# A change to a kernel

A Trainium2 kernel in raw Bass for eight cores. Each change is traced through the code before it is run; then its result is given, and at the end why.

## The inputs

From the reference program:

~~~python
D_MODEL = 1024
BATCH = 4
SEQ = 4096
DEPTH = 1
PLE_DIM = 256
HEAD_DIM = 64
DILATED_CFG = ((128, 1), (512, 4), (2048, 16))
N_GROUPS = 3
HEADS_PER_GROUP = 8
ATT_HEADS = N_GROUPS * HEADS_PER_GROUP
ATT_QKV = ATT_HEADS * HEAD_DIM
ATT_OUT = HEADS_PER_GROUP * HEAD_DIM
ROT_DIM = HEAD_DIM // 4
ROPE_THETA = 500000.0
GLA_HEADS = 4
GLA_DK = 128
GLA_DV = 256
GLA_KEY = GLA_HEADS * GLA_DK
GLA_VAL = GLA_HEADS * GLA_DV
GLA_GATE_RANK = 16
GLA_TAU = 16.0
GLA_CHUNK = 64
EPS = 1e-6
IN_SPLITS = (ATT_QKV, ATT_QKV, ATT_QKV, ATT_OUT,
             GLA_KEY, GLA_KEY, GLA_VAL, GLA_GATE_RANK, GLA_VAL,
             D_MODEL, D_MODEL)
IN_COLS = sum(IN_SPLITS)
def setup_inputs(seed: int = 0) -> dict:
    key = jax.random.key(seed)
    ks = jax.random.split(key, 18)
    f32 = jnp.float32
    def nrm(k, shape, fan_in):
        return jax.random.normal(k, shape, f32) * (fan_in ** -0.5)
    def gain(k, shape):
        return 1.0 + 0.1 * jax.random.normal(k, shape, f32)
    return {
        "x": jax.random.normal(ks[0], (BATCH, SEQ, D_MODEL), f32),
        "p": jax.random.normal(ks[1], (DEPTH, BATCH, SEQ, PLE_DIM), f32),
        "positions": jnp.broadcast_to(jnp.arange(SEQ, dtype=jnp.int32), (BATCH, SEQ)),
        "norm_g": gain(ks[2], (DEPTH, D_MODEL)),
        "w_in": nrm(ks[3], (DEPTH, D_MODEL, IN_COLS), D_MODEL),
        "qk_norm_q": gain(ks[4], (DEPTH, HEAD_DIM)),
        "qk_norm_k": gain(ks[5], (DEPTH, HEAD_DIM)),
        "gla_gate_w2": nrm(ks[6], (DEPTH, GLA_GATE_RANK, GLA_KEY), GLA_GATE_RANK),
        "gla_gate_b": 0.1 * jax.random.normal(ks[7], (DEPTH, GLA_KEY), f32),
        "gla_norm_g": gain(ks[8], (DEPTH, GLA_DV)),
        "w_att_proj": nrm(ks[9], (DEPTH, ATT_OUT, D_MODEL), ATT_OUT),
        "w_gla_proj": nrm(ks[10], (DEPTH, GLA_VAL, D_MODEL), GLA_VAL),
        "w_out": nrm(ks[11], (DEPTH, D_MODEL, D_MODEL), D_MODEL),
        "ple_norm_g": gain(ks[12], (DEPTH, D_MODEL)),
        "w_ple_gate": nrm(ks[13], (DEPTH, D_MODEL, D_MODEL), D_MODEL),
        "w_ple": nrm(ks[14], (DEPTH, PLE_DIM, D_MODEL), PLE_DIM),
    }
~~~

## The kernel

This version passes the check below. Parts that the changes do not touch are left out, as marked.

~~~python
import numpy as np
import ml_dtypes
import concourse.bass as bass
import concourse.mybir as mybir
from concourse.bass_utils import run_bass_kernel_spmd
F32 = mybir.dt.float32
BF16 = mybir.dt.bfloat16
I32 = mybir.dt.int32
AF = mybir.ActivationFunctionType
ALU = mybir.AluOpType
AX = mybir.AxisListType
NPBF = ml_dtypes.bfloat16
D = 1024
T = 2048
NT = T // 128
EPS = 1e-6
C_QA, C_KA, C_VA, C_ZA, C_QG, C_KG, C_VG, C_GLR, C_ZG, C_GA, C_GB = (
# ... lines 18 to 37 left out
        self.d, self.gidx, self.r, self.B, self.halo = d, gidx, r, B, halo
        self.n = n
        self.m = m
        self.L0 = r + d * 128 * B
        self.J = B - 16 // d
        self.kt, self.vt, self.qt = tile, tile + 1, tile + 2
        self.prev_halo = False
def _schedule():
    blocks, NB = _blocks()
    groups, n, m, tile = [], 0, 0, 0
    for gidx, (d, gi) in enumerate(GROUPS):
        lst = []
        for (r, B, halo, bid) in blocks[d]:
# ... lines 51 to 59 left out
GRP, NB = _schedule()
ALLB = [b for g in GRP for b in g]
NTILE = ALLB[-1].qt + 1
OWN_THROUGH = [sum(1 for b in ALLB[:i + 1] if not b.halo) for i in range(NB)]
FREED_BY = {}
for _b in ALLB:
    FREED_BY[_b.kt] = ("k_free", _b.n + 1)
    FREED_BY[_b.vt] = ("v_free", _b.n + 1)
    if not _b.halo:
        FREED_BY[_b.qt] = ("q_free", _b.m + 1)
# ... lines 70 to 78 left out
def group_columns(g):
    if g < 2:
        gi = GROUPS[g + 1][1]
# ... lines 82 to 87 stand in the diff
        self.count = 0
        self.dram(nc)
        self.sbuf()
        self.banks = [nc.alloc_psum_tensor("bank%d" % i, [128, 512], F32).ap() for i in range(8)]
        self.bankb = [b.bitcast(BF16) for b in self.banks]
# ... lines 93 to 95 left out
        self.xs = din("xs", [4096, D], F32)
# ... lines 97 to 99 left out
        self.cbf_d = din("cbf", [128, 13 * 128], BF16)
        self.trif_d = din("trif", [128, 128], F32)
        self.ng_d = din("ng", [128, D], F32)
        self.png_d = din("png", [128, D], F32)
        self.gq_d = din("gqb", [128, 64], F32)
        self.gk_d = din("gkb", [128, 64], F32)
        self.gqk_d = din("gqk", [128, 2], F32)
        self.gn_d = din("gnb", [128, 256], F32)
        self.w2_d = din("w2aug", [32, 512], F32)
# ... lines 109 to 118 left out
    def alloc(self, name, shape, dt):
        nbytes = int(np.prod(shape[1:])) * (4 if dt in (F32, I32) else 2)
        off = (self.top + 63) // 64 * 64
        self.top = off + nbytes
        assert self.top <= 229344, ("SBUF overflow", self.top)
        self.count += 1
        return self.nc.alloc_sbuf_tensor_at("%s_%d" % (name, self.count), list(shape), dt, offset=off).ap()
    def ring(self, name, n, shape, dt):
        return [self.alloc(name, shape, dt) for _ in range(n)]
    def sbuf(self):
        self.top = 16512
        self.cbf = self.alloc("cbf", [128, 13 * 128], BF16)
# ... lines 131 to 135 left out
        self.trif = self.alloc("trif", [128, 128], F32)
        self.gqb = self.alloc("gqb", [128, 64], F32)
        self.gkb = self.alloc("gkb", [128, 64], F32)
        self.gnb = self.alloc("gnb", [128, 256], F32)
        self.w2aug = self.alloc("w2aug", [32, 512], F32)
        self.gqk = self.alloc("gqk", [128, 2], F32)
        self.gprod = self.alloc("gprod", [128, 1], F32)
        end = self.top
        self.top = dead
        self.pTb = [self.alloc("pTb", [128, T], BF16)]
        assert self.top <= end
        self.top = end
# ... lines 148 to 152 left out
        self.wbuf = self.ring("wbuf", 2, [128, 8, 1536], BF16)
# ... lines 154 to 162 left out
        self.top = base
# ... lines 164 to 179 left out
    def sbuf_gla(self, tables, base):
# ... lines 181 to 184 left out
        self.ktT = [second[:, 8192 + k * 512:8192 + (k + 1) * 512] for k in range(8)]
        self.Wvg = self.uaT.rearrange("p c t -> p (c t)").rearrange("p (c n) -> p c n", c=8)
        self.top = tables
        self.xg = [first[:, k * 1024:(k + 1) * 1024] for k in range(12)] + self.ring("xg", 4, [128, D], BF16)
        self.xt = self.ring("xt", 2, [128, D], F32)
        assert self.top <= base
        self.top = base
        self.ef = self.ring("ef", 2, [128, 512], F32)
# ... lines 193 to 195 left out
        self.ktk4 = self.ring("ktk", 2, [128, 4, 4, 128], BF16)
        self.Wgl = self.alloc("Wgl", [128, 8, 16], BF16)
# ... lines 198 to 204 stand in the diff
        am = self.alloc("am", [128, 2, 512], BF16)
        ubst = self.alloc("ubst", [128, 2, 8, 128], BF16)
# ... lines 207 to 213 stand in the diff
        self.vg = [vg[:, k] for k in range(2)]
# ... lines 215 to 221 stand in the diff
        self.kd4 = [x.rearrange("p (i f) -> p i f", f=512) for x in flats]
        self.kd = [[k[:, i] for i in range(4)] for k in self.kd4]
        self.xt += [ubst.rearrange("p a c t -> p (a c t)").bitcast(F32), self.U.rearrange("p h e -> p (h e)")]
        self.top = self.xbase + 24576
# ... lines 226 to 229 left out
        self.angr = self.ring("angr", 2, [128, NB, 8], F32)
        self.kf = self.alloc("kf", [128, NB, 8], F32)
        self.sinT = self.alloc("sinT", [128, NB, 8], F32)
# ... lines 233 to 240 stand in the diff
    def sbuf_merge(self, base, limit):
        self.Wzg = self.wbuf[1][:, :, 0:1024]
        self.Wza = self.wbuf[1][:, :, 1024:1536]
        self.ubT = self.hTh.rearrange("p c t -> p (c t)").rearrange("p (j c t) -> p j c t", c=8, t=128)
        self.top = base
# ... lines 246 to 251 stand in the diff
        self.top = limit
        self.yT = self.alloc("yT", [128, 8, T], BF16)
# ... lines 254 to 259 left out
    def sbuf_final(self, base, limit):
        first = self.hTo.rearrange("p c t -> p (c t)").bitcast(F32)
        second = self.hTh.rearrange("p c t -> p (c t)").bitcast(F32)
        self.x1 = [(first if J < 8 else second)[:, (J % 8) * 1024:(J % 8 + 1) * 1024] for J in range(NT)]
        third = self.uaT.rearrange("p c t -> p (c t)")
        self.top = base
# ... lines 266 to 284 stand in the diff
    "gtab", "rot", "tr", "kT", "qT", "scores", "ex", "pv", "pvA_out", "pvB_out", "rl", "uab", "ua_tr", "ua", "gprod",
# ... lines 286 to 294 left out
def sp_program(nc, m, s):
# ... lines 296 to 325 stand in the diff
    sp.dma_start(out=m.invt, in_=m.invf).then_inc(s["pos_in"], 16)
def sp_attention(nc, m, s):
    sp = nc.sync
    last = GRP[2][0]
    for i, a, b, c, e in iterations():
# ... lines 331 to 347 left out
        if c is not None and c.d != 1:
            sp.wait_ge(s["pvA_out"], c.m + 1)
            sp.wait_ge(s["pvB_out"], c.m + 1)
            row0 = (512 * c.J + c.r) if c.d == 4 else c.r
            sp.dma_start(out=m.scr[c.d][row0:row0 + 127 * c.d + 1:c.d, :],
                         in_=m.ost[c.m % 3].rearrange("p b e -> p (b e)")).then_inc(s["st_out%d" % (c.m % 3)], 16)
# ... lines 354 to 361 stand in the diff
            sp.wait_ge(s["x1"], 2 * (J - 2))
        sp.dma_start(out=m.xt5[J % 3], in_=m.xs[T + J * 128:T + (J + 1) * 128, :]).then_inc(s["xr_in%d" % (J % 3)], 16)
def pe_program(nc, m, s):
# ... lines 365 to 367 left out
    pe_merge(nc, m, s)
# ... lines 369 to 389 stand in the diff
            pe.wait_ge(s["kT"], b.n)
        if b.m >= 1:
            pe.wait_ge(s["qT"], b.m)
        if b.d == 1 and b.J >= 3:
            pe.wait_ge(s["ua"], b.J - 2)
        pe.wait_ge(s["rot"], b.n + 1)
        for w in range(1 if b.halo else 2):
            flat = m.kqn[b.n % 3][:, w].rearrange("p h e -> p (h e)")
            for c in range(4):
                t = pe.transpose(out=pvw[:, w, c, :], in_=flat[:, c * 128:(c + 1) * 128], identity=m.ident)
        t.then_inc(s["tr"], 1)
# ... lines 401 to 435 left out
        J = b.J
# ... lines 437 to 447 left out
        bank = m.banks[6 + st]
# ... lines 449 to 461 left out
    def gla_last():
        pe.wait_ge(s["ubb"], 64)
        pe.wait_ge(s["vg"], 32)
        pe.wait_ge(s["U"], 60)
        uv = m.bankb[3].rearrange("p (c t) -> p c t", t=128)
        for c in range(8):
            t = pe.transpose(out=uv[:, c, :], in_=m.ubb[1][:, c * 128:(c + 1) * 128], identity=m.ident)
        t.then_inc(s["ub_ps"], 1)
    for i, a, b, c, e in iterations():
        if i == 2:
            pe.wait_ge(s["ubT"], 16)
        if i == 3:
            pe.wait_ge(s["v_one"], 7)
            pe.wait_ge(s["am"], 16)
        if i in GROUP_START[1:3]:
            pe.wait_ge(s["w2_in%d" % (GROUP_START.index(i) - 1)], 96)
        if c is not None:
# ... lines 479 to 486 stand in the diff
            if c.d == 1:
                others(c, 0)
# ... lines 489 to 505 stand in the diff
                pe.wait_ge(s["k_free"], NB)
                pe.wait_ge(s["v_free"], NB)
                pe.wait_ge(s["q_free"], 48)
            z_product(nc, m, s, i - NB)
def unit_tokens(m, u):
    src, b = (m.hTh, 3 - u // 4) if u < 16 else (m.hTo, (u - 16) // 4)
    return [src[:, c, b * 512:(b + 1) * 512] for c in range(8)]
def unit_tile(u):
# ... lines 514 to 525 stand in the diff
    def gate_rows(g, bank):
        if g >= 6:
            pe.wait_ge(s["ktT"], 4 * g)
        hT_wait(pe, s, min(4 * g + 4, 32))
        hs = unit_tokens(m, 4 * g)
        for c in range(8):
            mm = pe.matmul(bank[0:16, :], lhsT=m.Wgl[:, c, :], rhs=hs[c], start=(c == 0), stop=(c == 7))
# ... lines 533 to 540 left out
        pe.matmul(m.banks[0], lhsT=m.w2aug[:, h * 128:(h + 1) * 128], rhs=m.glr, start=True, stop=True).then_inc(
            s["lgt_ps"], 1)
    def k_proj(u):
        h = u % 4
        bank = m.banks[(1, 3)[u % 2] if u < 16 else 1]
        if u >= 17:
            pe.wait_ge(s["ktT"], u)
        elif u >= 2:
            pe.wait_ge(s["ktT"], u - 1)
        if u >= 20 and u % 4 == 0:
            pe.wait_ge(s["glr"], u // 4 + 1)
        if u == 0:
            pe.wait_ge(s["wk_in"], 64)
        hs = unit_tokens(m, u)
        for c in range(8):
            mm = pe.matmul(bank, lhsT=m.Wkg[:, c, h * 128:(h + 1) * 128], rhs=hs[c], start=(c == 0), stop=(c == 7))
        mm.then_inc(s["k_ps"], 1)
    def q_proj(u):
        h = u % 4
        bank = m.banks[3 if u < 20 else 0]
# ... lines 561 to 568 left out
        for c in range(8):
            mm = pe.matmul(bank, lhsT=m.Wqg[:, c, h * 128:(h + 1) * 128], rhs=hs[c], start=(c == 0), stop=(c == 7))
        mm.then_inc(s["q_ps"], 1)
    def k_transposes(u):
        bank = (2, 5)[u % 2] if u < 16 else 2
        tv = m.bankb[bank][:, 0:512].rearrange("p (i t) -> p i t", t=128)
        pe.wait_ge(s["ktT"], u + 1)
        if u >= 17:
# ... lines 577 to 582 stand in the diff
        t.then_inc(s["kt_ps"], 1)
# ... lines 584 to 589 stand in the diff
            it, i = 3 - k // 4, k % 4
            mm = pe.matmul(m.banks[6 + c % 2], lhsT=m.xg[k][:, c * 128:(c + 1) * 128], rhs=m.kd[it][i],
                           start=(k == 0), stop=(k == 15))
        mm.then_inc(s["gt_ps"], 1)
    def halo_state(c):
# ... lines 595 to 597 left out
        for h in range(4):
            mm = pe.matmul(m.banks[4 + h // 2][:, (h % 2) * 256:(h % 2 + 1) * 256], lhsT=m.GT[c % 2][:, h * 128:(h + 1) * 128],
# ... lines 600 to 636 left out
    def outputs(j):
# ... lines 638 to 640 left out
        for hp in range(2):
# ... lines 642 to 645 left out
            for hh in range(2):
# ... lines 647 to 653 left out
                mm = pe.matmul(reg, lhsT=m.am[j % 2][:, h, :], rhs=m.vg[j % 2][:, h * 256:(h + 1) * 256],
                               start=False, stop=True)
            mm.then_inc(s["o_ps"], 1)
# ... lines 657 to 685 stand in the diff
        if x >= 1:
            logits(u)
        if x == 0:
# ... lines 689 to 698 stand in the diff
            k_transposes(u - 1)
    halo_state(7)
    k_transposes(19)
    for j in range(16):
# ... lines 703 to 711 left out
        if j < 12:
            logits(u)
# ... lines 714 to 719 stand in the diff
        if j >= 1:
            out_transposes(j - 1)
Z_TILES = [(tg, which, fc) for tg in range(4) for which, n in (("g", 8), ("a", 4)) for fc in range(n)]
def z_product(nc, m, s, k):
    pe = nc.tensor
    tg, which, fc = Z_TILES[k]
    W = m.Wzg if which == "g" else m.Wza
    if k >= 8:
        pe.wait_ge(s["sz"], k - 7)
    for c in range(8):
        mm = pe.matmul(m.banks[k % 8], lhsT=W[:, c, fc * 128:(fc + 1) * 128],
                       rhs=m.hTo[:, c, tg * 512:(tg + 1) * 512], start=(c == 0), stop=(c == 7))
    mm.then_inc(s["z_ps"], 1)
def pe_z(nc, m, s):
# ... lines 734 to 737 left out
    for k in range(3, 48):
# ... lines 739 to 747 stand in the diff
            pe.wait_ge(s["m_in%d" % (fc % 3)], 64 * (fc // 3 + 1))
        B = [m.banks[(4 * it + k) % 8] for k in range(4)]
# ... lines 750 to 766 left out
def pe_final(nc, m, s):
# ... lines 768 to 770 left out
    def out_proj(J):
        for half in range(2):
            if J >= 2:
                pe.wait_ge(s["x1"], 2 * (J - 2) + half + 1)
            for c in range(8):
                mm = pe.matmul(m.banks[2 * (J % 2) + half], lhsT=m.yT[:, c, J * 128:(J + 1) * 128],
                               rhs=m.Wo[:, c, half * 512:(half + 1) * 512], start=(c == 0), stop=(c == 7))
            mm.then_inc(s["o_mm"], 1)
    def transposes(J):
        pe.wait_ge(s["xm"], J + 1)
        if J >= 2:
            pe.wait_ge(s["xnT"], J - 1)
        tv = m.bankb[4 + J % 2].rearrange("p (c t) -> p c t", t=128)
        for c in range(8):
            t = pe.transpose(out=tv[:, c, :], in_=m.xn5[J % 2][:, c * 128:(c + 1) * 128], identity=m.ident)
        t.then_inc(s["f_tr"], 1)
    def ple(J):
        for half in range(2):
            if J >= 2:
                pe.wait_ge(s["sg5m"], 2 * (J - 2) + half + 1)
            for c in range(2):
                mm = pe.matmul(m.banks[4 * (J % 2) + half], lhsT=m.pTb[c][:, J * 128:(J + 1) * 128],
                               rhs=m.Wpl[:, c, half * 512:(half + 1) * 512], start=(c == 0), stop=(c == 1))
            mm.then_inc(s["ple_mm"], 1)
    def gate(J):
        pe.wait_ge(s["xnT"], J + 1)
        for half in range(2):
            if J >= 2:
                pe.wait_ge(s["sg5"], 2 * (J - 2) + half + 1)
            for c in range(8):
# ... lines 801 to 814 stand in the diff
    act_gla(nc, m, s)
    act_attention(nc, m, s)
    act_z(nc, m, s)
# ... lines 818 to 827 stand in the diff
            act.wait_ge(s[TILE_DONE[k - 2][0]], TILE_DONE[k - 2][1])
        act.activation(out=m.rs[k % 2], in_=m.ssq[k % 2], func=AF.Ln, bias=EPS).then_inc(s["lnv"], 1)
# ... lines 830 to 837 stand in the diff
        if c is not None:
# ... lines 839 to 845 stand in the diff
                act.wait_ge(s["ssq"], a.n + a.m - 1)
            act.activation(out=m.sqs[(a.n + a.m) % 2], in_=m.banks[a.kt % 3], func=AF.Square, scale=0.125).then_inc(
# ... lines 848 to 867 left out
def act_exp(nc, m, s, c, st):
    act = nc.scalar
    act.wait_ge(s["scores"], 2 * c.m + st + 1)
    for which in range(2):
        e = 4 * c.m + 2 * st + which
        if e >= 4:
            act.wait_ge(s["pv"], e - 3)
# ... lines 875 to 887 stand in the diff
        act.activation(out=col, in_=col, func=AF.Exp, scale=-0.5).then_inc(s["x_rs"], 1)
    def sines():
        for k, dst in enumerate((m.sinT, m.cosT)):
# ... lines 891 to 896 left out
    def gate(u):
        ef = m.ef[u % 2]
        act.wait_ge(s["lgt_ps"], u + 1)
        if u >= 2:
            act.wait_ge(s["ek"], u - 1)
        if u >= 18:
            act.wait_ge(s["qtT"], u - 17)
            act.wait_ge(s["dec"], u - 17)
        act.activation(out=ef, in_=m.banks[0], func=AF.Exp, scale=-1.0).then_inc(s["ef"], 1)
        act.wait_ge(s["ef"], u + 1)
        act.activation(out=ef, in_=ef, func=AF.Ln, bias=1.0).then_inc(s["sp"], 1)
    def decays(u):
        ef, h = m.ef[u % 2], u % 4
# ... lines 910 to 922 left out
        act.wait_ge(s["dec"], u - 15)
        act.activation(out=ef, in_=ef, func=AF.Exp, scale=-1.0 / 16).then_inc(s["eq"], 1)
    def halo_rows(c):
# ... lines 926 to 933 stand in the diff
            act.wait_ge(s["v_ps"], 2 * j + half + 1)
            if j >= 2:
                act.wait_ge(s["kv_ps"], 2 * (j - 1))
# ... lines 937 to 967 left out
    for u in range(16):
        gate(u + 1)
# ... lines 970 to 976 stand in the diff
        if x >= 1:
            gate(u)
# ... lines 979 to 984 stand in the diff
        act.activation(out=m.Sb[1][:, half * 512:(half + 1) * 512], in_=m.banks[4 + half], func=AF.Copy).then_inc(s["sb0"], 1)
    for j in range(16):
# ... lines 987 to 990 left out
        if j < 12:
            gate(u)
# ... lines 993 to 998 stand in the diff
def act_z(nc, m, s):
    act = nc.scalar
    act.wait_ge(s["rot"], NB)
# ... lines 1002 to 1010 left out
    for it in range(32):
# ... lines 1012 to 1016 left out
def act_final(nc, m, s):
# ... lines 1018 to 1020 left out
    def stats(J):
        col = m.ss5[:, J:J + 1]
        act.wait_ge(s["x1"], 2 * J + 2)
        if J >= 1:
            act.wait_ge(s["f_sq"], J)
# ... lines 1026 to 1046 stand in the diff
    dve_z(nc, m, s)
# ... lines 1048 to 1074 left out
def dve_tables(nc, m, s):
    v = nc.vector
    v.tensor_tensor(out=m.gprod, in0=m.gqk[:, 0:1], in1=m.gqk[:, 1:2], op=ALU.mult).then_inc(s["gprod"], 1)
    v.wait_ge(s["table"], 2)
    for w, gain in enumerate((m.gkb, m.gqb)):
        for half in range(2):
            here = slice(8 * half, 8 * half + 8)
            there = slice(8 - 8 * half, 16 - 8 * half)
            v.tensor_tensor(out=m.cosg[:, :, w, here], in0=m.cosT, in1=gain[:, here].unsqueeze(1).to_broadcast([128, NB, 8]),
                            op=ALU.mult)
            x = v.scalar_tensor_tensor(out=m.sing[:, :, w, here], in0=m.sinT, scalar=-1.0 if half == 0 else 1.0,
# ... lines 1086 to 1096 stand in the diff
        v.tensor_copy(out=m.ubst[1], in_=m.bankb[3].rearrange("p (c t) -> p c t", t=128)).then_inc(s["ubT"], 1)
# ... lines 1098 to 1105 left out
        bank = m.banks[tile % 3].rearrange("p (h e) -> p h e", e=64)
# ... lines 1107 to 1134 left out
    def merged(c, st):
        J = c.J
# ... lines 1137 to 1140 left out
        v.reciprocal(out=m.rl[st], in_=b4[:, :, 64]).then_inc(s["rl"], 1)
        v.wait_ge(s["rl"], 2 * J + st + 1)
        if J >= 2:
# ... lines 1144 to 1153 stand in the diff
            pvw = m.bankb[3].rearrange("p (w c t) -> p w c t", w=2, t=128)
# ... lines 1155 to 1179 left out
        if a is not None:
# ... lines 1181 to 1187 stand in the diff
        if c is not None and c.d == 1:
            merged(c, 1)
def dve_gla(nc, m, s):
# ... lines 1191 to 1194 left out
    v.wait_ge(s["g_zero"], 3)
# ... lines 1196 to 1208 stand in the diff
        if u < 16:
            v.tensor_tensor_scan(out=ef, data0=ef, data1=ef, initial=0.0, op0=ALU.add, op1=ALU.max).then_inc(s["cum"], 1)
# ... lines 1211 to 1217 left out
    def keys(u):
        bank = m.banks[(1, 3)[u % 2] if u < 16 else 1]
# ... lines 1220 to 1225 left out
        v.tensor_tensor(out=m.ktT[unit_tile(u)], in0=bank, in1=m.ek[u % 2], op=ALU.mult).then_inc(s["ktT"], 1)
    def queries(u):
        bank = m.banks[3 if u < 20 else 0]
        v.wait_ge(s["q_ps"], u - 15)
# ... lines 1230 to 1235 stand in the diff
    def key_rows(u):
        bank = (2, 5)[u % 2] if u < 16 else 2
        h = u % 4
        tv = m.bankb[bank][:, 0:512].rearrange("p (i t) -> p i t", t=128)
        v.wait_ge(s["kt_ps"], u + 1)
        if u < 16:
            dst = m.kd4[u // 4][:, :, h * 128:(h + 1) * 128]
        else:
            dst = m.ktk4[(u // 4) % 2][:, :, h, :]
        if u >= 24:
            v.wait_ge(s["kv_ps"], 2 * (4 * ((u - 24) // 4) + 4))
        v.tensor_copy(out=dst, in_=tv).then_inc(s["ktk"], 1)
# ... lines 1248 to 1260 left out
                v.tensor_tensor(out=m.U[:, h, :], in0=m.U[:, h, :], in1=kv, op=ALU.add).then_inc(s["U"], 1)
# ... lines 1262 to 1267 left out
    def out_norm(j):
# ... lines 1269 to 1271 left out
        for h in range(4):
            v.scalar_tensor_tensor(out=m.ubb[j % 2][:, h * 256:(h + 1) * 256],
                                   in0=m.banks[6 + h // 2][:, (h % 2) * 256:(h % 2 + 1) * 256],
                                   scalar=m.ss3[:, h:h + 1], in1=m.gnb, op0=ALU.mult, op1=ALU.mult).then_inc(s["ubb"], 1)
    def out_rows(j):
# ... lines 1277 to 1285 stand in the diff
    normalise(3)
    rows(1)
# ... lines 1288 to 1293 left out
    for u in range(16):
        sums(u + 1)
# ... lines 1296 to 1306 stand in the diff
            sums(u)
# ... lines 1308 to 1324 stand in the diff
            out_rows(j - 2)
# ... lines 1326 to 1330 left out
        if j < 12:
            sums(u)
# ... lines 1333 to 1340 stand in the diff
        if j == 13:
# ... lines 1342 to 1350 left out
    for k, (tg, which, fc) in enumerate(Z_TILES):
# ... lines 1352 to 1358 left out
            v.tensor_tensor(out=dst, in0=dst, in1=m.sz[k % 2], op=ALU.mult).then_inc(s["z_out"], 1)
def dve_merge(nc, m, s):
# ... lines 1361 to 1363 left out
    for it in range(32):
        fc, tg = it // 4, it % 4
        B = [m.banks[(4 * it + k) % 8] for k in range(4)]
# ... lines 1367 to 1374 left out
        v.tensor_tensor(out=m.yT[:, fc, tg * 512:(tg + 1) * 512], in0=m.y1[it % 2], in1=m.sg[1], op=ALU.add).then_inc(
            s["yT"], 1)
def dve_final(nc, m, s):
    v = nc.vector
# ... lines 1379 to 1384 stand in the diff
            v.wait_ge(s["o_mm"], 2 * J + half + 1)
# ... lines 1386 to 1400 stand in the diff
# ... lines 1401 to 1403 left out
            v.tensor_tensor(out=sg, in0=m.banks[4 * (J % 2) + half], in1=sg, op=ALU.mult).then_inc(s["sg5m"], 1)
# ... lines 1405 to 1413 left out
def columns(m, c0, c1, col, width):
    return m.w_in[c0 * 128:c1 * 128, col:col + width].rearrange("(c p) n -> p c n", p=128)
# ... lines 1416 to 1421 stand in the diff
        pool.wait_ge(s["k_ps"], 2 * k + 1)
        pool.dma_start(out=m.Wqg[:, 4 * k:4 * k + 4, :], in_=columns(m, 4 * k, 4 * k + 4, C_QG, 512)).then_inc(s["wq_in"], 16)
    for k in range(4):
        pool.wait_ge(s["k_ps"], 2 * k + 5)
        c, col = 4 * (k % 2), 512 * (k // 2)
        pool.dma_start(out=m.Wvg[:, c:c + 4, col:col + 512], in_=columns(m, c, c + 4, C_VG + col, 512)).then_inc(s["wv_in"], 16)
    pool.wait_ge(s["gt_ps"], 8)
    for j in range(16):
        if j < 6:
            pool.wait_ge(s["v_ps"], 2 * j + 2)
            o, col = ((512, C_KA + 1024), (1024, C_VA + 1024), (0, C_QA + 1024))[j // 2]
# ... lines 1433 to 1463 left out
    for fc in range(8):
        if fc >= 3:
            pool.wait_ge(s["y_ps"], 8 * (fc - 2))
        for (nch, off), src in zip(FC_PART, srcs):
# ... lines 1468 to 1486 left out
    for J in range(NT):
# ... lines 1488 to 1509 left out
    cbf = np.concatenate([ident, m_prev, m_cur, m_halo, tri, m_prev, m_cur, m_prev, m_cur,
                          m_halo, m_cur, m_halo, m_cur], axis=1).astype(NPBF)
# ... lines 1512 to 1517 left out
    blocks, NB = _blocks()
# ... lines 1519 to 1521 left out
    w2aug = np.zeros((32, 512), np.float32)
    w2aug[0:16] = gla_gate_w2[0]
    w2aug[16] = gla_gate_b[0]
# ... lines 1525 to 1538 left out
    for core in range(8):
        b, hf = core // 2, core % 2
        cbf, tri = _host_consts(hf)
        xs = np.zeros((4096, D), np.float32)
# ... lines 1543 to 1566 left out
    for core in range(8):
# ... lines 1568 to 1570 left out
~~~

## The check

Each version is built for the chip and then run in the instruction-level simulator with its race detector on. The run must end, and the outputs must be finite and agree with the reference within bounds. A version can fail by a data race, a semaphore race, a deadlock, NaN or inf, wrong values, a read of memory that it has not written, or a refusal by the build. The simulator fills memory that was never written with NaN and refuses most reads of bytes that still belong to an earlier tile.

## Change 1, to the kernel above

~~~diff
--- before.py
+++ after.py
@@ -82,6 +82,14 @@
         return ((0, C_QA + gi * 512), (512, C_KA + gi * 512), (1024, C_VA + gi * 512))
     return ((0, C_ZG), (512, C_ZG + 512), (1024, C_ZA))
 X_ORDER = [j for b in (3, 2, 1, 0) for j in range(4 * b, 4 * b + 4)] + list(range(16, 32))
+X_STEPS = ([[0, 1, 2, 3]] + [[4, 5], [6, 7]] + [[t] for t in range(8, 22)] + [[22, 23], [24, 25], [26, 27], []]
+           + [[28], [29], [30], [31], []])
+def x_slot(t):
+    return t % 4 if t < 28 else t % 2
+X_BEFORE = [max([p for p in range(t) if x_slot(p) == x_slot(t)], default=None) for t in range(32)]
+X_USES = [sum(1 for p in range(t) if x_slot(p) == x_slot(t)) for t in range(32)]
+def x_bank(t):
+    return 6 + t % 2 if t < 22 else 2
 class Memory:
     def __init__(self, nc):
         self.nc = nc
@@ -198,7 +206,7 @@
         self.ngb = self.alloc("ngb", [128, D], F32)
         qt = self.alloc("qtT", [128, 8, 4, 128], BF16)
         self.qtT = [qt[:, k] for k in range(8)]
-        self.xn = [qt[:, 2 * k:2 * k + 2].rearrange("p a i t -> p (a i t)") for k in range(4)]
+        self.xn = [qt[:, 2 * k:2 * k + 2].rearrange("p a i t -> p (a i t)") for k in (2, 3)]
         late = self.alloc("late", [128, 2, 1024], BF16)
         self.U = self.alloc("U", [128, 4, 256], F32)
         vg = self.alloc("vg", [128, 2, 1024], BF16)
@@ -207,7 +215,7 @@
         ubb = self.alloc("ubb", [128, 2, 1024], BF16)
         self.junk3 = self.alloc("junk", [128, 256], BF16)
         self.dec = self.alloc("dec", [128, 4, 16], F32)
-        self.ss1 = self.dec.rearrange("p h j -> p (h j)")[:, 0:32]
+        self.ss1 = self.alloc("ssx", [128, 32], F32)
         self.nr = self.ring("nr", 5, [128, 4], F32)
         self.ss3 = self.alloc("ss", [128, 4], F32)
         self.Sb = [late[:, k] for k in range(2)]
@@ -215,7 +223,6 @@
         self.ubb = [ubb[:, k] for k in range(2)]
         self.GT = [am[:, k] for k in range(2)]
         self.am = [g.rearrange("p (h t) -> p h t", t=128) for g in self.GT]
-        self.junk = am.rearrange("p a n -> p (a n)")
         self.ubst = [ubst[:, k] for k in range(2)]
         self.ktk = [self.ktk4[k // 4][:, k % 4] for k in range(8)]
         flats = [x.rearrange("p a b -> p (a b)") for x in (late, ubb, vg)] + [self.ktk4[1].rearrange("p i h t -> p (i h t)")]
@@ -233,8 +240,9 @@
         self.cosT = self.alloc("cosT", [128, NB, 8], F32)
         assert self.top <= self.xbase + 24576 + 16384
     def xn_of(self, t):
-        j = X_ORDER[t]
-        return self.xg[j] if j < 16 else self.xn[t % 4]
+        if t < 16:
+            return self.xg[X_ORDER[t]]
+        return self.xn[t % 2] if t < 28 else self.xg[12 + t % 4]
     def hT_of(self, t):
         j = X_ORDER[t]
         return (self.hTh if j < 16 else self.hTo)[:, :, (j % 16) * 128:(j % 16 + 1) * 128]
@@ -246,6 +254,7 @@
         self.wfc = self.ring("wfc", 3, [128, 28, 128], BF16)
         self.sg = self.ring("sg", 2, [128, 512], F32)
         self.y1 = self.ring("yb", 2, [128, 512], F32)
+        self.merge_top = self.top
         assert self.top <= limit
         self.top = limit
         self.sz = self.ring("sz", 2, [128, 512], F32)
@@ -266,19 +275,21 @@
         fourth = self.alloc("xnT", [128, 8192], BF16)
         self.xnT = [(third if J < 8 else fourth)[:, (J % 8) * 1024:(J % 8 + 1) * 1024].rearrange("p (c t) -> p c t", t=128)
                     for J in range(NT)]
-        self.xt5 = self.ring("xr", 3, [128, D], F32)
         self.o5 = self.ring("of", 2, [128, D], F32)
         self.xn5 = self.ring("xm", 2, [128, D], BF16)
+        assert self.top <= self.merge_top
+        self.top = self.merge_top
+        self.xt5 = self.ring("xr", 3, [128, D], F32)
+        self.pngb = self.alloc("pngb", [128, D], F32)
         self.junk5 = self.alloc("junk", [128, D], BF16)
         self.ss5 = self.alloc("ss", [128, NT], F32)
-        self.pngb = self.alloc("pngb", [128, D], F32)
         self.sg5 = self.xt5[0:2]
         assert self.top <= limit, (self.top, limit)
     def hsrc(self, L0, n, step, c):
         src, s = (self.hTh, L0) if L0 < T else (self.hTo, L0 - T)
         return src[:, c, s:s + (n - 1) * step + 1:step]
 SIGNALS = (
-    "const_a", "const_b", "pos_in", "x_in0", "x_in1", "x_in2", "x_in3", "wgl_in", "wk_in", "wq_in", "wv_in", "w1_in", "w2_in0", "w2_in1", "w2_in2",
+    "cbf_in", "ngb_in", "w2_in", "const_b", "pos_in", "x_in0", "x_in1", "x_in2", "x_in3", "wgl_in", "wk_in", "wq_in", "wv_in", "w1_in", "w2_in0", "w2_in1", "w2_in2",
     "x_sq", "x_ln", "x_rs", "xn", "x_tr", "hT",
     "posf", "ang", "angstep", "angle", "table",
     "v_one", "k_mm", "v_mm", "q_mm", "k_free", "v_free", "q_free", "sqk", "sqq", "ssq", "lnv", "rs", "rt1", "rt2",
@@ -296,30 +307,26 @@
     sp_gla(nc, m, s)
     sp_attention(nc, m, s)
     sp_final(nc, m, s)
-def unit_tiles(u):
-    return range(4 + 2 * u, min(6 + 2 * u, 32))
 def sp_gla(nc, m, s):
     sp = nc.sync
     def x_load(t):
         j = X_ORDER[t]
-        if t >= 4:
-            sp.wait_ge(s["xn"], t - 3)
-        sp.dma_start(out=m.xt[t % 4], in_=m.xs[j * 128:(j + 1) * 128, :]).then_inc(s["x_in%d" % (t % 4)], 16)
+        if X_BEFORE[t] is not None:
+            sp.wait_ge(s["xn"], X_BEFORE[t] + 1)
+        sp.dma_start(out=m.xt[x_slot(t)], in_=m.xs[j * 128:(j + 1) * 128, :]).then_inc(s["x_in%d" % x_slot(t)], 16)
     x_load(0)
-    sp.dma_start(out=m.cbf, in_=m.cbf_d).then_inc(s["const_a"], 16)
-    sp.dma_start(out=m.ngb, in_=m.ng_d).then_inc(s["const_a"], 16)
     x_load(1)
+    sp.dma_start(out=m.cbf, in_=m.cbf_d).then_inc(s["cbf_in"], 16)
+    sp.dma_start(out=m.ngb, in_=m.ng_d).then_inc(s["ngb_in"], 16)
     x_load(2)
     x_load(3)
-    sp.dma_start(out=m.w2aug, in_=m.w2_d).then_inc(s["const_b"], 16)
-    x_load(4)
-    x_load(5)
-    for dst, src in ((m.trif, m.trif_d), (m.gqb, m.gq_d), (m.gkb, m.gk_d), (m.gqk, m.gqk_d),
-                     (m.gnb, m.gn_d)):
+    sp.dma_start(out=m.w2aug, in_=m.w2_d).then_inc(s["w2_in"], 16)
+    for t in range(4, 8):
+        x_load(t)
+    for dst, src in ((m.trif, m.trif_d), (m.gqb, m.gq_d), (m.gkb, m.gk_d), (m.gqk, m.gqk_d), (m.gnb, m.gn_d)):
         sp.dma_start(out=dst, in_=src).then_inc(s["const_b"], 16)
-    for u in range(13):
-        for t in unit_tiles(u + 1):
-            x_load(t)
+    for t in range(8, 32):
+        x_load(t)
     sp.wait_ge(s["k_ps"], 32)
     sp.wait_ge(s["q_ps"], 16)
     sp.dma_start(out=m.posi, in_=m.posb).then_inc(s["pos_in"], 16)
@@ -354,8 +361,7 @@
 FC_PART = ((4, 0), (8, 4), (8, 12), (8, 20))
 def sp_final(nc, m, s):
     sp = nc.sync
-    sp.wait_ge(s["yT"], 32)
-    sp.wait_ge(s["y_ps"], 64)
+    sp.wait_ge(s["z_ps"], 48)
     sp.dma_start(out=m.pngb, in_=m.png_d).then_inc(s["png_in"], 16)
     for J in range(NT):
         if J >= 3:
@@ -369,21 +375,17 @@
     pe_final(nc, m, s)
 def hT_wait(eng, s, n):
     eng.wait_ge(s["hT"], n)
+def attn_project(nc, m, s, b, tile, col, done):
+    pe = nc.tensor
+    W = m.wbuf[b.gidx % 2][:, :, col:col + 512]
+    if tile >= 3:
+        who, count = FREED_BY[tile - 3]
+        pe.wait_ge(s[who], count)
+    for c in range(8):
+        mm = pe.matmul(m.banks[tile % 3], lhsT=m.hsrc(b.L0, 128, b.d, c), rhs=W[:, c, :], start=(c == 0), stop=(c == 7))
+    mm.then_inc(s[done], 1)
 def pe_attention(nc, m, s):
     pe = nc.tensor
-    pe.wait_ge(s["w1_in"], 96)
-    pe.wait_ge(s["qtT"], 16)
-    pe.wait_ge(s["ef"], 32)
-    pe.wait_ge(s["ktT"], 32)
-    pe.wait_ge(s["ubT"], 15)
-    def project(b, tile, col, done):
-        W = m.wbuf[b.gidx % 2][:, :, col:col + 512]
-        if tile >= 3:
-            who, count = FREED_BY[tile - 3]
-            pe.wait_ge(s[who], count)
-        for c in range(8):
-            mm = pe.matmul(m.banks[tile % 3], lhsT=m.hsrc(b.L0, 128, b.d, c), rhs=W[:, c, :], start=(c == 0), stop=(c == 7))
-        mm.then_inc(s[done], 1)
     def transposes(b):
         pvw = m.bankb[3].rearrange("p (w c t) -> p w c t", w=2, t=128)
         if b.n >= 1:
@@ -479,8 +481,8 @@
             scores(c, 0)
         if b is not None:
             transposes(b)
-        if a is not None:
-            project(a, a.kt, 512, "k_mm")
+        if a is not None and i >= 2:
+            attn_project(nc, m, s, a, a.kt, 512, "k_mm")
         if e is not None:
             out_transposes(e)
         if c is not None:
@@ -489,17 +491,17 @@
             pv(c, 0, 0)
             pv(c, 0, 1)
             scores(c, 1)
-        if a is not None:
-            project(a, a.vt, 1024, "v_mm")
-        if i == 0:
-            gla_last()
+        if a is not None and i >= 1:
+            attn_project(nc, m, s, a, a.vt, 1024, "v_mm")
         if c is not None:
             if c.d == 1:
                 others(c, 1)
             pv(c, 1, 0)
             pv(c, 1, 1)
         if a is not None and not a.halo:
-            project(a, a.qt, 0, "q_mm")
+            attn_project(nc, m, s, a, a.qt, 0, "q_mm")
+        if i == 1:
+            gla_last()
         if NB <= i < NB + 3:
             if i == NB:
                 pe.wait_ge(s["w2_in2"], 96)
@@ -514,12 +516,14 @@
     return (u // 4) % 2 * 4 + u % 4
 def pe_gla(nc, m, s):
     pe = nc.tensor
-    pe.wait_ge(s["const_a"], 32)
+    pe.wait_ge(s["cbf_in"], 16)
     def x_transposes(t):
         pe.wait_ge(s["xn"], t + 1)
-        if t >= 2:
+        if t >= 22:
+            pe.wait_ge(s["hT"], t)
+        elif t >= 2:
             pe.wait_ge(s["hT"], t - 1)
-        pv = m.bankb[6 + t % 2].rearrange("p (c t) -> p c t", t=128)
+        pv = m.bankb[x_bank(t)].rearrange("p (c t) -> p c t", t=128)
         for c in range(8):
             x = pe.transpose(out=pv[:, c, :], in_=m.xn_of(t)[:, c * 128:(c + 1) * 128], identity=m.ident)
         x.then_inc(s["x_tr"], 1)
@@ -577,6 +581,8 @@
             pe.wait_ge(s["ktk"], u)
         elif u >= 2:
             pe.wait_ge(s["ktk"], u - 1)
+        if 16 <= u < 20:
+            pe.wait_ge(s["hT"], min(26 + 2 * (u - 16), 28))
         src = m.ktT[unit_tile(u)]
         for i in range(4):
             t = pe.transpose(out=tv[:, i, :], in_=src[:, i * 128:(i + 1) * 128], identity=m.ident)
@@ -584,6 +590,7 @@
     def halo_rows(c):
         if c == 0:
             pe.wait_ge(s["ktk"], 16)
+            pe.wait_ge(s["hT"], 22)
         if c >= 2:
             pe.wait_ge(s["gt"], c - 1)
         for k in range(16):
@@ -657,29 +664,35 @@
     def out_transposes(j):
         pe.wait_ge(s["ubb"], 4 * j + 4)
         pe.wait_ge(s["ktk"], min(20 + j + 1, 32))
-        if j >= 1:
+        if j < 3:
+            pe.wait_ge(s["hT"], 30 + j)
+        if j == 14:
+            pe.wait_ge(s["vg"], 32)
+            pe.wait_ge(s["U"], 60)
+        elif j >= 1:
             pe.wait_ge(s["ubT"], j)
-        uv = m.bankb[2].rearrange("p (c t) -> p c t", t=128)
+        uv = m.bankb[4 if j == 14 else 2].rearrange("p (c t) -> p c t", t=128)
         for c in range(8):
             t = pe.transpose(out=uv[:, c, :], in_=m.ubb[j % 2][:, c * 128:(c + 1) * 128], identity=m.ident)
         t.then_inc(s["ub_ps"], 1)
-    for t in range(4):
+    for t in X_STEPS[0]:
         x_transposes(t)
     pe.wait_ge(s["wgl_in"], 16)
     gate_rows(0, m.banks[4])
     pe.wait_ge(s["g_zero"], 3)
-    pe.wait_ge(s["const_b"], 96)
+    pe.wait_ge(s["w2_in"], 16)
     logits(0)
+    k_proj(0)
     for u in range(16):
         logits(u + 1)
         if u % 4 == 2:
             if u >= 6:
                 pe.wait_ge(s["glr"], u // 4 + 1)
             gate_rows(u // 4 + 1, m.banks[4])
-        k_proj(u)
         if u >= 1:
+            k_proj(u)
             k_transposes(u - 1)
-        for t in unit_tiles(u):
+        for t in X_STEPS[1 + u]:
             x_transposes(t)
     for x in range(4):
         u = 16 + x
@@ -689,10 +702,15 @@
             k_proj(u)
             k_transposes(15)
         halo_rows(2 * x)
+        if X_STEPS[17 + x]:
+            pe.wait_ge(s["ktk"], 16 + max(0, x - 1))
+            x_transposes(X_STEPS[17 + x][0])
         if x >= 1:
             k_proj(u)
             halo_state(2 * x - 1)
         halo_rows(2 * x + 1)
+        if X_STEPS[17 + x]:
+            x_transposes(X_STEPS[17 + x][1])
         q_proj(u)
         halo_state(2 * x)
         if x >= 1:
@@ -714,6 +732,20 @@
             k_proj(u)
         if j < 15:
             state_sum(j)
+        for t in X_STEPS[21 + j] if j < 4 else ():
+            pe.wait_ge(s["ktk"], 20 + j)
+            x_transposes(t)
+        if j == 13:
+            pe.wait_ge(s["w1_in"], 96)
+            pe.wait_ge(s["qtT"], 16)
+            pe.wait_ge(s["ef"], 32)
+            attn_project(nc, m, s, ALLB[0], ALLB[0].kt, 512, "k_mm")
+        if j == 14:
+            pe.wait_ge(s["ktT"], 32)
+            attn_project(nc, m, s, ALLB[0], ALLB[0].vt, 1024, "v_mm")
+        if j == 15:
+            pe.wait_ge(s["ubT"], 14)
+            attn_project(nc, m, s, ALLB[1], ALLB[1].kt, 512, "k_mm")
         outputs(j)
         if j < 12:
             q_proj(u)
@@ -739,9 +771,11 @@
         z_product(nc, m, s, k)
 def pe_merge(nc, m, s):
     pe = nc.tensor
-    pe.wait_ge(s["z_out"], 48)
     for it in range(32):
         fc, tg = it // 4, it % 4
+        if fc == 0:
+            pe.wait_ge(s["z_out"], 12 * (tg + 1))
+            pe.wait_ge(s["sz"], 44 if it == 0 else 48)
         tok = slice(tg * 512, (tg + 1) * 512)
         wt = m.wfc[fc % 3]
         if tg == 0:
@@ -801,14 +835,18 @@
                 mm = pe.matmul(m.banks[4 * (J % 2) + 2 + half], lhsT=m.xnT[J][:, c, :],
                                rhs=m.Wpg[:, c, half * 512:(half + 1) * 512], start=(c == 0), stop=(c == 7))
             mm.then_inc(s["pg_mm"], 1)
-    for J in range(NT + 2):
-        if J < NT:
-            out_proj(J)
+    for J in range(NT):
+        out_proj(J)
         if J >= 2:
             transposes(J - 2)
+    pe.wait_ge(s["x1"], 30)
+    ple(0)
+    transposes(14)
     pe.wait_ge(s["x1"], 32)
+    gate(0)
+    transposes(15)
     pe.wait_ge(s["xnT"], 16)
-    for J in range(NT):
+    for J in range(1, NT):
         ple(J)
         gate(J)
 def act_program(nc, m, s):
@@ -818,10 +856,9 @@
     act_merge(nc, m, s)
     act_final(nc, m, s)
 def act_attention(nc, m, s):
+    act_turns(nc, m, s, 1, NB + 4)
+def act_turns(nc, m, s, lo, hi):
     act = nc.scalar
-    act.wait_ge(s["kv_ps"], 30)
-    act.wait_ge(s["qtT"], 16)
-    own_before = None
     def inverse_root(k):
         act.wait_ge(s["ssq"], k + 1)
         if k >= 2:
@@ -830,8 +867,13 @@
         act.wait_ge(s["lnv"], k + 1)
         act.activation(out=m.rs[k % 2], in_=m.rs[k % 2], func=AF.Exp, scale=-0.5).then_inc(s["rs"], 1)
     for i, a, b, c, e in iterations():
-        if i == 1:
+        if not lo <= i < hi:
+            continue
+        if i == 0:
+            act.wait_ge(s["kv_ps"], 30)
+            act.wait_ge(s["qtT"], 16)
             act.wait_ge(s["gtab"], 1)
+        own_before = ALLB[i - 1] if 1 <= i <= NB and not ALLB[i - 1].halo else None
         if i == 3:
             act.wait_ge(s["ubT"], 16)
             act.wait_ge(s["u_st1"], 128)
@@ -839,7 +881,6 @@
             act_exp(nc, m, s, c, 0)
         if own_before is not None:
             inverse_root(own_before.n + own_before.m + 1)
-        own_before = a if a is not None and not a.halo else None
         if a is not None:
             act.wait_ge(s["k_mm"], a.n + 1)
             if a.n + a.m >= 2:
@@ -875,13 +916,14 @@
         act.activation(out=m.PT[e % 4], in_=m.banks[4 + which], func=AF.Exp, scale=0.125).then_inc(s["ex"], 1)
 def act_gla(nc, m, s):
     act = nc.scalar
-    act.wait_ge(s["const_a"], 32)
     def stats(t):
         col = m.ss1[:, t:t + 1]
-        act.wait_ge(s["x_in%d" % (t % 4)], 16 * (t // 4 + 1))
-        if t >= 1:
-            act.wait_ge(s["x_sq"], t)
-        act.activation(out=m.junk, in_=m.xt[t % 4], func=AF.Square, accum_out=col).then_inc(s["x_sq"], 1)
+        act.wait_ge(s["x_in%d" % x_slot(t)], 16 * (X_USES[t] + 1))
+        if 18 <= t < 28:
+            act.wait_ge(s["x_tr"], t - 1)
+        elif t >= 28:
+            act.wait_ge(s["gt_ps"], 8)
+        act.activation(out=m.xn_of(t), in_=m.xt[x_slot(t)], func=AF.Square, accum_out=col).then_inc(s["x_sq"], 1)
         act.wait_ge(s["x_sq"], t + 1)
         act.activation(out=col, in_=col, func=AF.Ln, scale=1.0 / D, bias=EPS).then_inc(s["x_ln"], 1)
         act.wait_ge(s["x_ln"], t + 1)
@@ -926,8 +968,6 @@
         act.wait_ge(s["gt_ps"], c + 1)
         if c >= 2:
             act.wait_ge(s["s_ps"], c - 1)
-        else:
-            act.wait_ge(s["x_sq"], 32)
         act.activation(out=m.GT[c % 2], in_=m.banks[6 + c % 2], func=AF.Copy).then_inc(s["gt"], 1)
     def values(j):
         for half in range(2):
@@ -970,7 +1010,7 @@
         if u % 4 == 2:
             gate_rows(u // 4 + 1, m.banks[4])
         decays(u)
-        for t in unit_tiles(u + 1):
+        for t in X_STEPS[2 + u]:
             stats(t)
     for x in range(4):
         u = 16 + x
@@ -979,6 +1019,8 @@
         decays(u)
         halo_rows(2 * x)
         halo_rows(2 * x + 1)
+        for t in X_STEPS[18 + x]:
+            stats(t)
     for half in range(2):
         act.wait_ge(s["s_ps"], 8)
         act.wait_ge(s["u0"], half + 1)
@@ -993,6 +1035,10 @@
             decays(u)
         if j < 15:
             states(j)
+        for t in X_STEPS[22 + j] if j < 4 else ():
+            stats(t)
+        if j == 15:
+            act_turns(nc, m, s, 0, 1)
         norms(j)
         if j == 13:
             sines()
@@ -1026,21 +1072,27 @@
         act.activation(out=m.junk5, in_=m.x1[J], func=AF.Square, accum_out=col).then_inc(s["f_sq"], 1)
         act.wait_ge(s["f_sq"], J + 1)
         act.activation(out=col, in_=col, func=AF.Sqrt, scale=1.0 / D, bias=EPS).then_inc(s["f_root"], 1)
-    for J in range(NT + 2):
-        if J < NT:
-            stats(J)
-        if J >= 2:
-            act.wait_ge(s["f_tr"], J - 1)
-            tv = m.bankb[4 + J % 2].rearrange("p (c t) -> p c t", t=128)
-            act.activation(out=m.xnT[J - 2], in_=tv, func=AF.Copy).then_inc(s["xnT"], 1)
-    act.wait_ge(s["x1"], 32)
-    for J in range(NT):
+    def transposed(J):
+        act.wait_ge(s["f_tr"], J + 1)
+        tv = m.bankb[4 + J % 2].rearrange("p (c t) -> p c t", t=128)
+        act.activation(out=m.xnT[J], in_=tv, func=AF.Copy).then_inc(s["xnT"], 1)
+    def gate(J):
         for half in range(2):
             hc = slice(half * 512, (half + 1) * 512)
             act.wait_ge(s["pg_mm"], 2 * J + half + 1)
             if J >= 2:
                 act.wait_ge(s["of"], 2 * (J - 2) + half + 1)
             act.activation(out=m.sg5[J % 2][:, hc], in_=m.banks[4 * (J % 2) + 2 + half], func=AF.Sigmoid).then_inc(s["sg5"], 1)
+    for J in range(NT):
+        stats(J)
+        if J >= 2:
+            transposed(J - 2)
+    transposed(14)
+    act.wait_ge(s["x1"], 32)
+    gate(0)
+    transposed(15)
+    for J in range(1, NT):
+        gate(J)
 def dve_program(nc, m, s):
     dve_gla(nc, m, s)
     dve_attention(nc, m, s)
@@ -1086,11 +1138,9 @@
                                        in1=gain[:, there].unsqueeze(1).to_broadcast([128, NB, 8]), op0=ALU.mult, op1=ALU.mult)
     x.then_inc(s["gtab"], 1)
 def dve_attention(nc, m, s):
+    dve_turns(nc, m, s, 1, NB + 4)
+def dve_turns(nc, m, s, lo, hi):
     v = nc.vector
-    v.wait_ge(s["gtab"], 1)
-    v.wait_ge(s["gprod"], 1)
-    v.wait_ge(s["kv_ps"], 30)
-    v.wait_ge(s["eq"], 16)
     def gla_last():
         v.wait_ge(s["ub_ps"], 16)
         v.wait_ge(s["u_st1"], 112)
@@ -1144,10 +1194,15 @@
             v.wait_ge(s["ua_tr"], J - 1)
         v.tensor_tensor(out=m.uab[J % 2][:, 4 * st:4 * st + 4, :], in0=b4[:, :, 0:64],
                         in1=m.rl[st].to_broadcast([128, 4, 64]), op=ALU.mult).then_inc(s["uab"], 1)
-    own_before = None
     for i, a, b, c, e in iterations():
-        p = own_before
-        own_before = a if a is not None and not a.halo else None
+        if not lo <= i < hi:
+            continue
+        if i == 0:
+            v.wait_ge(s["gtab"], 1)
+            v.wait_ge(s["gprod"], 1)
+            v.wait_ge(s["kv_ps"], 30)
+            v.wait_ge(s["eq"], 16)
+        p = ALLB[i - 1] if 1 <= i <= NB and not ALLB[i - 1].halo else None
         if p is not None:
             sums(p.n + p.m + 1, "sqq", p.m + 1)
         if b is not None:
@@ -1181,7 +1236,7 @@
             norm_tile(a.n + a.m, a.kt, a.n, 0, "k_free")
             if a.halo:
                 rotary(a)
-        if i == 0:
+        if i == 1:
             gla_last()
         if i == 2:
             v.wait_ge(s["u_st1"], 128)
@@ -1196,13 +1251,11 @@
     v.memset(m.rmask[:, 0:512:128], 0.0).then_inc(s["g_zero"], 1)
     def normalise(t):
         v.wait_ge(s["x_rs"], t + 1)
-        if t >= 20:
-            v.wait_ge(s["x_tr"], t - 3)
-        v.scalar_tensor_tensor(out=m.xn_of(t), in0=m.xt[t % 4], scalar=m.ss1[:, t:t + 1], in1=m.ngb, op0=ALU.mult,
+        v.scalar_tensor_tensor(out=m.xn_of(t), in0=m.xt[x_slot(t)], scalar=m.ss1[:, t:t + 1], in1=m.ngb, op0=ALU.mult,
                                op1=ALU.mult).then_inc(s["xn"], 1)
     def rows(t):
         v.wait_ge(s["x_tr"], t + 1)
-        v.tensor_copy(out=m.hT_of(t), in_=m.bankb[6 + t % 2].rearrange("p (c t) -> p c t", t=128)).then_inc(s["hT"], 1)
+        v.tensor_copy(out=m.hT_of(t), in_=m.bankb[x_bank(t)].rearrange("p (c t) -> p c t", t=128)).then_inc(s["hT"], 1)
     def sums(u):
         ef, h = m.ef[u % 2], u % 4
         v.wait_ge(s["sp"], u + 1)
@@ -1230,6 +1283,8 @@
         v.wait_ge(s["eq"], u - 15)
         if u >= 24:
             v.wait_ge(s["o_ps"], 2 * (4 * ((u - 24) // 4) + 4))
+        if u == 20:
+            v.wait_ge(s["x_tr"], 28)
         v.scalar_tensor_tensor(out=m.qtT[unit_tile(u)], in0=bank.rearrange("p (i t) -> p i t", t=128), scalar=128.0 ** -0.5,
                                in1=m.ef[u % 2].rearrange("p (i t) -> p i t", t=128), op0=ALU.mult, op1=ALU.mult).then_inc(
             s["qtT"], 1)
@@ -1277,9 +1332,9 @@
         v.wait_ge(s["ub_ps"], j + 1)
         if j >= 2:
             v.wait_ge(s["u_st%d" % (j % 2)], 16 * (j // 2))
-        uv = m.bankb[2].rearrange("p (c t) -> p c t", t=128)
+        uv = m.bankb[4 if j == 14 else 2].rearrange("p (c t) -> p c t", t=128)
         v.tensor_copy(out=m.ubst[j % 2], in_=uv).then_inc(s["ubT"], 1)
-    v.wait_ge(s["const_a"], 32)
+    v.wait_ge(s["ngb_in"], 16)
     for t in range(3):
         normalise(t)
     rows(0)
@@ -1296,11 +1351,10 @@
         keys(u)
         if u >= 1:
             key_rows(u - 1)
-        for t in unit_tiles(u):
+        for t in X_STEPS[1 + u]:
             rows(t)
-        for t in unit_tiles(u + 1):
+        for t in X_STEPS[2 + u]:
             normalise(t)
-    v.wait_ge(s["x_tr"], 32)
     for x in range(4):
         u = 16 + x
         if x >= 1:
@@ -1308,17 +1362,23 @@
         if x == 0:
             keys(u)
             key_rows(15)
-        else:
+        for t in X_STEPS[17 + x][:1]:
+            rows(t)
+        if x >= 1:
             keys(u)
+        for t in X_STEPS[17 + x][1:]:
+            rows(t)
         queries(u)
         if x >= 1:
             key_rows(u - 1)
+        for t in X_STEPS[18 + x]:
+            normalise(t)
     key_rows(19)
     for half in range(2):
         v.wait_ge(s["s_ps"], 8)
         v.tensor_copy(out=m.U[:, 2 * half:2 * half + 2, :], in_=m.banks[4 + half].rearrange("p (h e) -> p h e", e=256)).then_inc(
             s["u0"], 1)
-    v.wait_ge(s["const_b"], 96)
+    v.wait_ge(s["const_b"], 80)
     for j in range(16):
         u = 20 + j
         if j >= 2:
@@ -1333,8 +1393,14 @@
             keys(u)
         if j < 15:
             states(j)
+        for t in X_STEPS[21 + j] if j < 4 else ():
+            rows(t)
         if j < 12:
             queries(u)
+        for t in X_STEPS[22 + j] if j < 4 else ():
+            normalise(t)
+        if j == 15:
+            dve_turns(nc, m, s, 0, 1)
         if j == 12:
             dve_positions(nc, m, s)
             dve_angles(nc, m, s, 0)
@@ -1379,6 +1445,15 @@
     v.wait_ge(s["y_ps"], 64)
     v.wait_ge(s["yT"], 32)
     v.wait_ge(s["png_in"], 16)
+    def normed(J):
+        col = m.ss5[:, J:J + 1]
+        v.wait_ge(s["f_root"], J + 1)
+        v.reciprocal(out=col, in_=col).then_inc(s["f_rec"], 1)
+        v.wait_ge(s["f_rec"], J + 1)
+        if J >= 2:
+            v.wait_ge(s["f_tr"], J - 1)
+        v.scalar_tensor_tensor(out=m.xn5[J % 2], in0=m.x1[J], scalar=col, in1=m.pngb, op0=ALU.mult, op1=ALU.mult).then_inc(
+            s["xm"], 1)
     for J in range(NT):
         for half in range(2):
             hc = slice(half * 512, (half + 1) * 512)
@@ -1386,15 +1461,10 @@
             v.wait_ge(s["xr_in%d" % (J % 3)], 16 * (J // 3 + 1))
             v.tensor_tensor(out=m.x1[J][:, hc], in0=m.banks[2 * (J % 2) + half], in1=m.xt5[J % 3][:, hc],
                             op=ALU.add).then_inc(s["x1"], 1)
-        col = m.ss5[:, J:J + 1]
-        v.wait_ge(s["x1"], 2 * J + 2)
-        v.wait_ge(s["f_root"], J + 1)
-        v.reciprocal(out=col, in_=col).then_inc(s["f_rec"], 1)
-        v.wait_ge(s["f_rec"], J + 1)
-        if J >= 2:
-            v.wait_ge(s["f_tr"], J - 1)
-        v.scalar_tensor_tensor(out=m.xn5[J % 2], in0=m.x1[J], scalar=col, in1=m.pngb, op0=ALU.mult, op1=ALU.mult).then_inc(
-            s["xm"], 1)
+        if J >= 1:
+            normed(J - 1)
+    v.wait_ge(s["x1"], 32)
+    normed(15)
     for J in range(NT):
         for half in range(2):
             hc = slice(half * 512, (half + 1) * 512)
@@ -1416,6 +1486,7 @@
 def pool_gla(nc, m, s):
     pool = nc.gpsimd
     pool.dma_start(out=m.Wgl, in_=columns(m, 0, 8, C_GLR, 16)).then_inc(s["wgl_in"], 16)
+    pool.wait_ge(s["x_in1"], 16)
     for k in range(4):
         pool.dma_start(out=m.Wkg[:, 2 * k:2 * k + 2, :], in_=columns(m, 2 * k, 2 * k + 2, C_KG, 512)).then_inc(s["wk_in"], 16)
     for k in range(2):
~~~

### Trace

1. The hunks in order.
   - `X_STEPS`, `x_slot`, `X_BEFORE`, `X_USES`, `x_bank`: the x tiles are spread later. Tiles 22..31 use bank 2; tiles 28..31 use `xt` slots 0 and 1.
   - `xn` has two buffers in `qtT` slots 4..7; `ss1` gets its own 128 bytes; `junk` is dropped; `xn_of` uses `xg[12..15]` for tiles 28..31.
   - Final-stage layout: `xt5` and `pngb` go above `merge_top`.
   - `const_a` is split into `cbf_in`, `ngb_in` and `w2_in`.
   - SP loads are reordered; `sp_final` waits `z_ps` 48.
   - `attn_project`: three projections move into PE's GLA turns 13..15, and `gla_last` moves to i = 1.
   - PE: bank 2 waits in `k_transposes`, `halo_rows`, `out_transposes` and `x_transposes`; output transpose 14 uses bank 4.
   - PE's merge waits move into its loop, and the final PE, ACT and DVE loops are re-sequenced; turn 0 of ACT and DVE attention runs inside j = 15; the pool queue waits `x_in1`.

2. Lists. `X_STEPS[0]` is 0..3, [1] is 4,5, [2] is 6,7, [3]..[16] are 8..21, [17] is 22,23, [18] is 24,25, [19] is 26,27, [20] is empty, [21]..[24] are 28..31 and [25] is empty. Slots: tile 28 follows 24 (`xn` 25), 29 follows 25, 30 follows 28, 31 follows 29. `X_USES[28]` = 7, so `x_in0` must reach 128; tile 30 needs 144. The counts match the loads. The `U` and `ubst` slots end with tiles 27 and 26, normalised by DVE at x = 1, before `u0`.

3. Is the Square output over `xn_of(t)` safe? Tiles 18..27 wait `x_tr >= t-1`, so tile t-2, the previous holder, is transposed. Tile 28 overwrites `xg[12]` after `gt_ps` 8, when all halo rows have been read. `normalise(t)` waits `x_rs` t+1, behind the Square. `queries(20)`, the first writer of `qtT` slot 4, waits `x_tr` 28. Closed.

4. Does that order hang? ACT u = 15, `stats(23)`, needs tile 21, transposed by PE at u = 15 after DVE's `normalise(21)` at u = 14. At x = 0, PE's tiles 22 and 23 feed ACT's `stats(24)` and `stats(25)`, then DVE's normalise, then PE at x = 1. At x = 3, `stats(28)` follows `gt_ps` 8. No cycle in the printed lines.

5. Bank 2 for x = 0..3. Tile 22 waits `ktk` 16 and `hT` 22. `k_transposes(16)` at x = 1 comes after tile 25 and waits `hT` 26. `k_transposes(17)` comes after tile 27 and waits `hT` 28. Tile 26 waits `ktk` 17. Each handover has both directions. `halo_rows(0)` takes bank 6 after `hT` 22, so rows 20 and 21 are read.

6. Bank 2 for j = 0..3. PE j = 0: `x_transposes(28)` waits `ktk` 20 and `hT` 28. Then come `outputs(0)` and `q_proj(20)`, with no output transposes. `k_transposes(20)` needs `ktT` 21, from `k_proj(20)` in j = 0. The printed tail of the loop holds no `k_transposes`, and `out_transposes(0)` at j = 1 waits `ktk` 21. So `k_transposes(20)` should stand in the left-out head of j = 1, before that output transpose.

7. What holds `k_transposes(20)` until DVE's `rows(28)` has read bank 2? Its body waits `ktT` 21 and `ktk` 20. The new wait is `if 16 <= u < 20`, which excludes u = 20. DVE j = 0 runs `keys(20)`, then `states(0)`, then `rows(28)`, then `queries(20)`. So `ktT` 21 is raised before `rows(28)`, and `ktk` 20 comes from `key_rows(19)`, earlier still. Neither reaches `hT` 29.

8. Could another wait imply `hT` 29? `outputs(0)` needs `am`, `vg` and state, and `q_proj(20)` needs bank 0; their wait lines are left out. `logits(21)` would have to follow `queries(20)` on bank 0, but it is printed after the left-out head. A `ubT` wait for the old handover would start only at output tile 0, which is not yet transposed. `hT` 30 in `out_transposes(0)` comes later. From j = 2 on, that wait does cover the handovers: `hT` 30, 31, 32 precede `k_transposes(21..23)`. Only tile 28 is uncovered in print.

9. Consequence: PE may write eight bits of work into bank 2 while VectorE still copies it. The Trainium skill's PSUM page says the hardware neither arbitrates nor stalls two engines on one bank and quadrant; they must be guarded by semaphore. Rows 28 could be overwritten, and the accesses are unordered in any case. "Eight bits of work" is corrected: the write is four 128-column transposes.

10. Early projections. Tile 0 uses bank 0 at j = 13 after `qtT` 16 and `ef` 32. Tile 1 uses bank 1 at j = 14 after `ktT` 32. Tile 2 uses bank 2 at j = 15 after `ubT` 14, past output tile 13. Output 14 in bank 4 waits `vg` 32 and `U` 60. At i = 1 the V projection of tile 3 waits `k_free` 1, raised by turn 0. `i == 2` still waits `ubT` 16. The skipped K and V projections are each issued once.

11. Turn 0 at j = 15 now precedes `out_norm(15)` if that stands in the left-out tail. The attention buffer layout is left out, so whether `kqn` or `sqs` overlay bytes that `outputs(15)` still reads cannot be settled. `gtab` needs `dve_tables` before this point; that call is left out too.

12. Merge: iteration 0 uses banks 0..3, last used by z 40..43, and waits `sz` 44. Iteration 1 waits 48. `z_out` 12(tg+1) covers each token group. `xt5` lies above `merge_top`, clear of `wfc`, `sg` and `y1`.

13. Final: `ple(0)` in banks 0 and 1 waits `x1` 30; `gate(0)` in banks 2 and 3 waits 32. `sg5[0]` is `xt5[0]`, last read for J = 15, and ACT waits `x1` 32. `normed(J)` is ordered by `f_root`. Transposes 14 and 15 wait `xnT` 13 and 14. No cycle. `const_b` 80 is five loads of 16.

14. Weighing: the one handover without a printed guard is bank 2 from `rows(28)` to `k_transposes(20)`. A left-out wait could close it, and turn 0 is a second unseen risk of the same kind. The forecast is a data race on bank 2, with moderate confidence.

Verdict before the run: it fails with a data race (chance of passing: 36 in 100).

### Result

The version failed with a data race.

~~~text
PsumBankConflict: PSUM bank conflict (core 0): PE WRITE(bank2) and the earlier DVE READ(bank2) both use PSUM bank 2, partitions 0-31, and nothing orders them: the earlier instruction is DVE instruction #151 and engine PE is only synchronized with DVE instructions through #150.
Prior Instruction I-13698 : DVE TensorCopy out=[dt.bfloat16@hTo_10_52_set+1536:[[16384, 128], [2048, 8], [1, 128]]] in=[dt.bfloat16@bank2_set:[[1024, 128], [1, 1024]]]  update:S[s_hT]++1
Current Instruction I-1453 :  PE Matmult out=[dt.bfloat16@bank2_set:[[1024, 128], [1, 128]]] in=[dt.bfloat16@cbf_1_43_set:[[1664, 128], [1, 128]], dt.bfloat16@wbuf_14_56_set+10240:[[12288, 128], [1, 128]]] start_tensor_calc=True stop_tensor_calc=True is_transpose=True tile_size=(128, 128) tile_position=(0, 0) 
~~~

## Trying a fix

Step 7. DVE #151 reads bank2 into `hTo+1536`, column block 12, so it is `rows(28)`. PE I-1453 reads `wbuf_14+10240`, which is `ktT[4]`, so it is `k_transposes(20)`. PE is synchronized only through #150; that call must wait for `hT` 29.

~~~diff
--- before.py
+++ after.py
@@ -584,4 +584,6 @@
         if 16 <= u < 20:
             pe.wait_ge(s["hT"], min(26 + 2 * (u - 16), 28))
+        if u == 20:
+            pe.wait_ge(s["hT"], 29)
         src = m.ktT[unit_tile(u)]
         for i in range(4):
~~~

`hT` 29 is raised by `rows(28)`, so PE cannot write bank 2 before that read ends. DVE reaches it from `k_proj(20)`, `state_sum(0)` and `x_transposes(28)`, all earlier on PE, so no cycle appears. Tiles 29 to 31 are covered by `hT` 30 to 32 in `out_transposes`. Turn 0 at j = 15, the early projections and the final layout rest partly on left-out lines and may hide a second fault; passing is likelier than not. Chance of passing: 72 in 100.

The patched version passed the check.

The run confirms that the added wait cures the fault: `hT` 29 is the read's own increment. The wait is issued only in `k_transposes(20)`, holds what PE issues after it as well, and keeps the whole change. Calling `rows(28)` before `keys(20)`, as x = 1 and 2 do with their first tile (x = 3 has none), would likely serve too, since `ktT` 21 would then come after that read, but was not tried. The patched version was not run on a chip.

## Why change 1 failed

The deciding rule, from the Trainium skill's PSUM page and the check's message, is that two engines on one bank and quadrant need semaphore ordering. Before the change x tiles stayed in banks 6 and 7, so no x copy shared a bank with the key transposes. The page says overlap on a chip gives `PSUM_COLLISION` and bad data; PE does `outputs(0)` and `q_proj(20)` in between, so harm is possible rather than certain.

The trace in hindsight. The forecast was right, by the real cause. Steps 6 to 8 decided it.

Step 9's "eight bits of work" is false, as the step itself says: the write is four 128-column transposes.

Step 1 has two slips that do not touch the forecast. The new wait in `halo_rows` guards banks 6 and 7, as step 5 has it, not bank 2. `const_a` was split only into `cbf_in` and `ngb_in`; `w2_in` was taken out of `const_b`, which is why that count fell from 96 to 80.

Step 6 inferred the place of `k_transposes(20)` in the left-out head of j = 1. Step 8 could not see the waits of `outputs(0)` and `q_proj(20)`; the message shows that none of them orders the pair. Its "Only tile 28 is uncovered" fits the patched version, which adds a single wait.

Step 10 took tiles 0 to 3 from a left-out schedule. Step 11's doubt about turn 0 rested on left-out buffers; the patched version keeps turn 0 and the check found no fault there.

To carry over. When a PSUM bank gains a second user for a range of tiles, pair every write with the read it replaces up to the last tile, and check that an index-bounded guard such as `16 <= u < 20` also covers the first handover beyond its end.
